# A change to a kernel

A Trainium2 kernel in raw Bass. Each change is traced through the code before it is run; then its result is given, and at the end why.

## The inputs

From the reference program:

~~~python
D_MODEL = 1024
BATCH = 1
SEQ = 256
DEPTH = 2
CHUNK = 64
N_A_LAYERS = DEPTH // 2
N_B_LAYERS = DEPTH - N_A_LAYERS
HEAD_DIM = 64
SB_HEADS = D_MODEL // HEAD_DIM
SB_BLOCK = 128
SW_Q_HEADS = D_MODEL // HEAD_DIM
SW_KV_HEADS = max(1, SW_Q_HEADS // 8)
SW_WINDOW = 128
SW_WINDOW_CHUNKS = SW_WINDOW // CHUNK
ROPE_THETA = 10000.0
N_GROUPS = 4
EXPERTS_PER_GROUP = 8
TOP_K_IN_GROUP = 2
EXPERT_FF = D_MODEL // 2
RMS_EPS = 1e-6
NEG_INF = -1e30
kernel_name = "yoco_stickbreak_swa_sink_hmoe"
_drawn_inputs = setup_inputs
def setup_inputs(seed: int = 0) -> dict:
    key = jax.random.key(seed)
    ks = jax.random.split(key, 20)
    f32 = jnp.float32
    D, NA, NB, L = D_MODEL, N_A_LAYERS, N_B_LAYERS, DEPTH
    G, Eg, F = N_GROUPS, EXPERTS_PER_GROUP, EXPERT_FF
    def nrm(k, shape, scale):
        return jax.random.normal(k, shape, f32) * scale
    def gain(k, shape):
        return 1.0 + 0.02 * jax.random.normal(k, shape, f32)
    sb_w = SB_HEADS * HEAD_DIM
    q_w = SW_Q_HEADS * HEAD_DIM
    kv_w = 2 * SW_KV_HEADS * HEAD_DIM
    return {
        "x": jax.random.normal(ks[0], (BATCH, SEQ, D), f32),
        "a_norm": gain(ks[1], (NA, D)),
        "a_w_qkv": nrm(ks[2], (NA, D, 3 * sb_w), D ** -0.5),
        "a_w_o": nrm(ks[3], (NA, sb_w, D), sb_w ** -0.5),
        "kv_norm": gain(ks[4], (D,)),
        "kv_w": nrm(ks[5], (D, kv_w), D ** -0.5),
        "b_norm": gain(ks[6], (NB, D)),
        "b_w_q": nrm(ks[7], (NB, D, q_w), D ** -0.5),
        "b_sinks": nrm(ks[8], (NB, SW_Q_HEADS), 0.5),
        "b_w_o": nrm(ks[9], (NB, q_w, D), q_w ** -0.5),
        "ffn_norm": gain(ks[10], (L, D)),
        "moe_w_group": nrm(ks[11], (L, D, G), D ** -0.5),
        "moe_b_group": nrm(ks[12], (L, G), 0.01),
        "moe_w_router": nrm(ks[13], (L, D, G, Eg), D ** -0.5),
        "moe_b_router": nrm(ks[14], (L, G, Eg), 0.01),
        "moe_w_gate": nrm(ks[15], (L, G, Eg, D, F), D ** -0.5),
        "moe_w_up": nrm(ks[16], (L, G, Eg, D, F), D ** -0.5),
        "moe_w_down": nrm(ks[17], (L, G, Eg, F, D), F ** -0.5),
        "final_norm": gain(ks[18], (D,)),
    }
def setup_inputs(seed=0):
    import zlib
    import numpy as np
    out = dict(_drawn_inputs(seed))
    spreads = {}
    factors = {'kv_norm': 3.284,
     'b_norm': 7.267,
     'b_sinks': 8.0,
     'moe_b_router': 3.561,
     'final_norm': 2.909}
    for name, (base, spread) in spreads.items():
        noise = np.random.default_rng([zlib.crc32(name.encode()), seed]).standard_normal(out[name].shape)
        drawn = base * np.exp(spread * noise) if base else spread * noise
        out[name] = __import__('jax').numpy.asarray(drawn.astype(out[name].dtype))
    for name, factor in factors.items():
        out[name] = (out[name] * factor).astype(out[name].dtype)
    return out
~~~

## The kernel

This version passes the check below. Parts that the changes do not touch are left out, as marked.

~~~python
from contextlib import ExitStack
import numpy as np
import concourse.bass as bass
from concourse import mybir
F32 = mybir.dt.float32
BF16 = mybir.dt.bfloat16
I32 = mybir.dt.int32
U32 = mybir.dt.uint32
ALU = mybir.AluOpType
ACT = mybir.ActivationFunctionType
AX = mybir.AxisListType
P = 128
SEQ, D = 256, 1024
T = SEQ // P
KD = D // P
DH = 64
HEADS = D // DH
PAIRS = HEADS // 2
KVH = 2
CHUNK = 64
NCH = SEQ // CHUNK
NG, NE = 4, 8
EXP = NG * NE
NPAD = 8
NLOG = NPAD + EXP
FF = D // 2
CAP = 32
QUAD = P // CAP
RING = 12
SLOT = 4096
SLOTS_GROUP = 3 * NE
N_A, N_B = 8, 5
WARM_START = 6
WARM_LAST = (3, 3, 3)
EPS = 1e-6
FAR = 10000.0
SCALE = DH ** -0.5
N_THR = SEQ // CAP - 1
N_GAIN = 5
A_ID = 0
A_GAIN = A_ID + P
A_REST = A_GAIN + N_GAIN * KD
A_IOTA = A_REST
A_THR = A_IOTA + CAP
A_ROUTER = A_THR + 8
A_BIAS = A_ROUTER + 2 * KD * NLOG
N_FIXED = A_BIAS + 2 * NLOG
A_TRI = N_FIXED
N_TRI = 4 * P
A_ROPE = A_TRI + N_TRI
C_COS, C_SIN, C_SINK = 0, T * DH, 2 * T * DH
N_ROPE = C_SINK + PAIRS
N_SMALL = A_ROPE + N_ROPE
SCR_A, SCR_B = 8, 4
A_AT = (0, 1, 2, 3, 4, 5, 6, 7)
B_AT = (10, 0, 1, 2, 3)
MOE_AT = (2 * (10, 11, 0, 1, 2, 3, 4, 5, 8, 9, 6, 7), 2 * (8, 9, 6, 7, 10, 11, 0, 1, 4, 5, 2, 3))
FREE_LAP = (9, 10, 11, 12, 13, 13, 14, 15, 16, 16, 17, 18)
def bc(ap, axis, n):
    shape = list(ap.shape)
    assert shape[axis] == 1
    shape[axis] = n
    return ap.broadcast_to(shape)
def in_slots(w, cols):
    w = np.asarray(w)[..., cols]
    k = w.shape[-2] // P
    return np.moveaxis(w.reshape(w.shape[:-2] + (k, P, w.shape[-1])), -3, -2)
def attention_slots(qkv, o):
    slots = [in_slots(qkv, slice(2 * D + 512 * i, 2 * D + 512 * (i + 1))) for i in range(2)]
    for i in range(4):
        cols = np.r_[256 * i:256 * (i + 1), D + 256 * i:D + 256 * (i + 1)]
        slots.append(in_slots(qkv, cols))
    slots += [in_slots(o, slice(512 * i, 512 * (i + 1))) for i in range(2)]
    return np.stack([a.reshape(P, SLOT) for a in slots])
def window_slots(kv, q, o):
    first = np.zeros((P, SLOT), np.float32)
    first[:, 0:KD * 256] = in_slots(kv, slice(0, 256)).reshape(P, -1)
    slots = [first]
    for w in (q, o):
        slots += [in_slots(w, slice(512 * i, 512 * (i + 1))).reshape(P, SLOT) for i in range(2)]
    return np.stack(slots)
def expert_slots(gate, up, down):
    both = np.stack([in_slots(gate, slice(None)), in_slots(up, slice(None))], 3)
    both = both.reshape(NG, NE, P, 2, 2, KD // 2, FF).transpose(0, 1, 4, 2, 3, 5, 6)
    last = in_slots(down, slice(None)).reshape(NG, NE, 1, P, SLOT)
    both = both.reshape(NG, NE, 2, P, SLOT)
    return np.concatenate([both, last], 2).reshape(NG * SLOTS_GROUP, P, SLOT)
# ... lines 88 to 109 left out
    half = DH // 2
# ... lines 111 to 118 left out
def build(nc, x, small_in, w_a, w_moe0, w_b, w_moe1, final_norm, out):
    w_moe = (w_moe0, w_moe1)
    ctx = ExitStack()
    with ctx:
        def sb(name, shape, dt=F32):
            return ctx.enter_context(nc.sbuf_tensor(name, shape, dt))
        def sem(name):
            return ctx.enter_context(nc.semaphore(name))
# ... lines 127 to 138 left out
        ss = sb("ss", [P, 3, T])
        npass = sb("npass", [P, 2], I32)
        cnt = sb("cnt", [P, 2])
        expo = sb("expo", [P, 1])
        ps = ctx.enter_context(nc.psum_tensor("ps", [P, 8, 512], F32))
        ident = par[:, A_ID:A_ID + P]
# ... lines 145 to 149 left out
        xg = xT
        def cutter(flat, size):
            at = [0]
            def cut(n):
                at[0] += n
                assert at[0] <= size
                return flat[:, at[0] - n:at[0]]
            return cut
        cut = cutter(ring[:, SCR_A:SCR_A + 2, :].rearrange("p b n -> p (b n)"), 2 * SLOT)
        v_rows = cut(T * D).rearrange("p (t n) -> p t n", t=T)
# ... lines 160 to 167 left out
        cut = cutter(ring[:, SCR_B:SCR_B + 2, :].rearrange("p b n -> p (b n)"), 2 * SLOT)
        q_rows = cut(T * D).rearrange("p (t n) -> p t n", t=T)
# ... lines 170 to 178 left out
            "p (t h a d) -> p t h a d", t=T, h=KVH, a=2)
        ropes = oT[:, 2:6, :].rearrange("p t n -> p (t n)").rearrange("p (b n) -> p b n", b=2)
        pT = xT[:, :, :].rearrange("p k n -> p (k n)").rearrange(
            "p (b m n) -> p b m n", b=2, m=PAIRS)
        flat_o = oT[:, :, :].rearrange("p k n -> p (k n)")
        cut = cutter(flat_o, KD * SEQ)
        yq = cut(D)
        selg = cut(T * NE * CAP).rearrange("p (t n) -> p t n", t=T)
        selT = cut(2 * T * P).rearrange("p (q t n) -> p q t n", q=2, t=T)
        tiny = cutter(flat_o, D)
        logit = tiny(T * NLOG).rearrange("p (t n) -> p t n", t=T)
        gtop8 = tiny(T * 8).rearrange("p (t n) -> p t n", t=T)
        etop8 = tiny(T * 8).rearrange("p (t n) -> p t n", t=T)
        esel = tiny(T * 8).rearrange("p (t n) -> p t n", t=T)
        goh = tiny(T * NG).rearrange("p (t n) -> p t n", t=T)
        gexp = tiny(T * NG).rearrange("p (t n) -> p t n", t=T)
        gsum = tiny(T)
        oh = tiny(2 * T * NE).rearrange("p (r t n) -> p r t n", r=2, t=T)
        prod = tiny(T * EXP).rearrange("p (t g e) -> p t g e", t=T, g=NG)
        e2 = tiny(T)
        w12 = tiny(2 * T).rearrange("p (r t) -> p r t", r=2)
        wsum = tiny(T * NE).rearrange("p (t n) -> p t n", t=T)
        msum = tiny(T * NE).rearrange("p (t n) -> p t n", t=T)
        thr = tiny(8)
        fgain = ring[:, MOE_AT[1][12], 0:D]
        flat_x = xT[:, :, :].rearrange("p k n -> p (k n)").rearrange("p (t n) -> p t n", t=T)
        acc = ps[:, 0:4, :].rearrange("p (t h) n -> p t h n", t=T)
        B_GU, B_Y, B_HT, B_SEL = 4, 5, 6, 7
        B_XG = (B_SEL, B_Y)
        first_in = sem("first_in")
        landed = [sem(f"landed{i}") for i in range(RING)]
        freed = sem("freed")
        x_in = [sem(f"x_in{t}") for t in range(T)]
# ... lines 212 to 218 left out
        squared = sem("squared")
# ... lines 220 to 270 left out
        selt_psum = sem("selt_psum")
        selt_done = sem("selt_done")
# ... lines 273 to 276 left out
        silu_done = sem("silu_done")
        hact_done = sem("hact_done")
        ht_psum = sem("ht_psum")
        ht_done = sem("ht_done")
        y_psum = sem("y_psum")
        y_act = sem("y_act")
        y_dve = sem("y_dve")
        summed = [sem(f"summed{t}") for t in range(T)]
        added = [sem(f"added{t}") for t in range(T)]
        counted = sem("counted")
        stored = sem("stored")
        block = ctx.enter_context(nc.Block())
        WO_BANKS = ((0, 1, 2, 3), (7, 2, 3, 7))
        PER = [[MOE_AT[l].count(b) for b in range(RING)] for l in range(2)]
        IN_A = [A_AT.count(b) for b in range(RING)]
        IN_B = [B_AT.count(b) for b in range(RING)]
        def slot(b):
            return ring[:, b, :]
        def wait_a(eng, i):
            eng.wait_ge(landed[A_AT[i]], 16)
        def wait_b(eng, i, its):
            b = B_AT[i]
            eng.wait_ge(landed[b], its * (16 * PER[0][b]) + 16 * (IN_A[b] + 1))
        def wait_m(eng, layer, s, its, lit):
            b = MOE_AT[layer][s]
            here = 16 * (IN_A[b] + layer * IN_B[b] + MOE_AT[layer][0:s].count(b) + 1)
            if layer == 0:
                eng.wait_ge(landed[b], lit * (16 * PER[0][b]) + here)
            else:
                eng.wait_ge(landed[b], its * (16 * PER[0][b]) + lit * (16 * PER[1][b]) + here)
        def rows_stand(eng, n, t):
            if n == 0:
                eng.wait_ge(x_in[t], 16)
            elif n % 2:
                eng.wait_ge(h_done, 4 * (n // 2) + 2 * (t + 1))
            else:
                eng.wait_ge(added[t], 2)
        def sums_stand(eng, t, its):
            eng.wait_ge(summed[t], its * 4)
        def passes(eng, layer, before, group, peel=False):
            def groups(first, r):
                with nc.Fori(first, NG, engines=[eng.engine], hint_back_edge=True) as g:
                    lit = g if r is None else eng.snap(r * NG + g)
                    group(g, eng.snap(lit + before), lit)
            if peel:
                group(0, before, 0)
                groups(1, None)
                eng.wait_ge(routed, layer + 1)
                n = eng.value_load(npass[0:1, layer:layer + 1], min_val=1, max_val=SEQ // CAP)
                with eng.If(n > 1):
                    with eng.Fori(1, n) as r:
                        groups(0, r)
                with eng.Else():
                    eng.nop()
                return n
            bound = eng.alloc_register(f"bound{layer}")
            eng.reg_mov(bound, 1)
            with nc.Fori(0, bound, engines=[eng.engine]) as r:
                groups(0, r)
                eng.wait_ge(routed, layer + 1)
                n = eng.value_load(npass[0:1, layer:layer + 1], min_val=1, max_val=SEQ // CAP)
                eng.reg_mov(bound, n)
            return n
        @block.sync
        def _(sp_):
            def load(b, src, its=0, used=0, n=SLOT):
                if isinstance(its, int):
                    if its * SLOTS_GROUP + used:
                        sp_.wait_ge(freed, its * SLOTS_GROUP + used)
                else:
                    sp_.wait_ge(freed, its * SLOTS_GROUP + used)
                sp_.dma_start(slot(b)[:, 0:n], src[:, 0:n]).then_inc(landed[b], 16)
            sp_.dma_start(h[:, 0, :], x[0, 0:P, :]).then_inc(x_in[0], 16)
            sp_.dma_start(par[:, 0:A_REST], small_in[:, 0:A_REST]).then_inc(const_in, 16)
            sp_.dma_start(h[:, 1, :], x[0, P:2 * P, :]).then_inc(x_in[1], 16)
            half = SLOT // 2
            sp_.dma_start(slot(0)[:, 0:half], w_a[0, :, 0:half]).then_inc(first_in, 16)
            sp_.dma_start(slot(0)[:, half:SLOT], w_a[0, :, half:SLOT]).then_inc(landed[0], 16)
            load(1, w_a[1])
            sp_.dma_start(tri, small_in[:, A_TRI:A_TRI + N_TRI]).then_inc(tri_in, 16)
            sp_.dma_start(par[:, A_REST:N_FIXED], small_in[:, A_REST:N_FIXED]).then_inc(params_in, 16)
            for i in range(2, N_A):
                load(A_AT[i], w_a[i])
            def load_group(layer, g, its, lit):
                for s in range(SLOTS_GROUP):
                    used = s + 1
                    if layer == 1:
                        used = FREE_LAP[s] if isinstance(lit, int) and s < RING else s + 1 + N_B + 1
                    src = w_moe[layer][bass.ds(g * SLOTS_GROUP + s, 1)].rearrange("a p n -> (a p) n")
                    load(MOE_AT[layer][s], src, its, used)
            def load_layer(layer, before):
                return passes(sp_, layer, before,
                              lambda g, its, lit: load_group(layer, g, its, lit), peel=True)
            n1 = load_layer(0, 0)
            its = sp_.snap(n1 * NG)
            for i in range(N_B):
                load(B_AT[i], w_b[i], its, MOE_AT[0].index(B_AT[i]) + 1, KD * 256 if i == 0 else SLOT)
                if i == 2:
                    sp_.wait_ge(freed, its * SLOTS_GROUP + MOE_AT[0].index(SCR_B + 1) + 1)
                    sp_.dma_start(angles_sinks, small_in[:, A_ROPE:N_SMALL]).then_inc(rope_in, 16)
            n2 = load_layer(1, its)
            sp_.wait_ge(freed, sp_.snap((n1 + n2) * NG) * SLOTS_GROUP + N_B + 1 + 1)
            sp_.dma_start(fgain, bc(final_norm.rearrange("(a n) -> a n", a=1), 0, P)
                          ).then_inc(fgain_in, 16)
            for i in range(2 * T):
                t, r = i // 2, slice(D // 2 * (i % 2), D // 2 * (i % 2 + 1))
                sp_.wait_ge(out_done, i + 1)
                sp_.dma_start(out[0, P * t:P * (t + 1), r], h[:, t, r]).then_inc(stored, 16)
            sp_.wait_ge(stored, 16 * 2 * T)
        @block.gpsimd
        def _(pool):
# ... lines 388 to 392 left out
            def norm(n):
                for t in range(T):
                    pool.wait_ge(squared, T * n + t + 1)
                    one = slice(t, t + 1)
                    nc.gpsimd.tensor_scalar(ss[:, 1, one], ss[:, 0, one], 1.0 / D, EPS, ALU.mult, ALU.add
# ... lines 398 to 401 left out
            def free(done, count):
                pool.wait_ge(done, count)
                pool.sem_inc(freed, 1)
            def free_experts(layer, before):
                pool.wait_ge(counted, layer + 1)
                nc.gpsimd.tensor_copy(npass[:, layer:layer + 1], cnt[:, 1:2]).then_inc(routed, 1)
                def free_group(g, it, lit):
                    for e in range(NE):
                        for done in (gu_half, gu_psum, y_psum):
                            free(done, it * NE + (e + 1))
                return passes(pool, layer, before, free_group)
# ... lines 413 to 422 left out
            nc.gpsimd.tensor_copy(counting[:, 0, :], strict)
            nc.gpsimd.tensor_scalar(counting[:, 1, :], nones, -1.0, None, ALU.mult).then_inc(prepared, 1)
            pool.wait_ge(prepared, 1)
            for i in range(2):
# ... lines 427 to 449 left out
            norm(4)
        @block.scalar
        def _(act):
            after_attention = ps[:, 5:7, :].rearrange("p b n -> p (b n)")
            def square(n, t, its=None):
                rows = h[:, t, :]
                if n == 4:
                    sums_stand(act, t, its)
                    rows = acc[:, t, :, :].rearrange("p h n -> p (h n)")
                else:
                    rows_stand(act, n, t)
                if n in (1, 3) and t:
                    act.wait_ge(squared, T * n + t)
                unread = (v_rows[:, t, :], after_attention, q_rows[:, t, :], after_attention,
                          flat_x[:, t, :])[n]
                nc.scalar.activation(unread, rows, ACT.Square,
                                     accum_out=ss[:, 0, t:t + 1]).then_inc(squared, 1)
            def store_transposed(n, t, gains):
                act.wait_ge(xt_psum, T * n + t + 1)
                for gi, dst in gains:
                    src = ps[:, 2 * t, :].rearrange("p (k q) -> p k q", k=4)
                    if gi is None:
                        last = nc.scalar.activation(dst[:, 0:4, P * t:P * (t + 1)], src, ACT.Copy)
                        continue
                    for k in range(4):
                        last = nc.scalar.activation(dst[:, k, P * t:P * (t + 1)], src[:, k, :], ACT.Copy,
                                                    scale=gain[:, gi, k:k + 1])
                last.then_inc(xt_act, 1)
            nc.scalar.memzero(idx8[:, 0, 0, 0:1]).then_inc(y_act, 1)
            for t in range(T):
                square(0, t)
# ... lines 481 to 484 left out
            def qk_store(m):
                act.wait_ge(qk_psum, m + 1)
                b = m % 2
                if m >= 2:
                    act.wait_ge(z_psum, m - 1)
                nc.scalar.activation(qT[:, b, :], ps[:, b, 0:SEQ], ACT.Copy, scale=SCALE)
                nc.scalar.activation(kT[:, b, :], ps[:, b, SEQ:2 * SEQ], ACT.Copy).then_inc(qk_done, 1)
            def exp_w(m):
                act.wait_ge(arg_done, m + 1)
                nc.scalar.activation(wA[:, m % 2, :, :], wA[:, m % 2, :, :], ACT.Exp).then_inc(w_done, 1)
# ... lines 495 to 513 left out
            def moe(layer, before):
                gi = 1 + 3 * layer
                for t in range(T):
                    square(1 + 2 * layer, t)
                    store_transposed(1 + 2 * layer, t, [(None, xT)])
                act.wait_ge(gsub_done, 2 * layer + 1)
                nc.scalar.activation(gexp[:, :, :], gexp[:, :, :], ACT.Exp).then_inc(gexp_done, 1)
                act.wait_ge(gsub_done, 2 * layer + 2)
                nc.scalar.activation(e2, e2, ACT.Exp).then_inc(gexp_done, 1)
                def group(g, it, lit):
                    for k in range(KD):
                        act.wait_ge(xg_psum, it * KD + (k + 1))
                        nc.scalar.activation(xg[:, k, :], ps[:, B_XG[k % 2], 0:NE * CAP], ACT.Copy,
                                             scale=gain[:, gi, k:k + 1]).then_inc(xg_done, 1)
                    for e in range(NE):
                        b = e % 2
                        if e == 1:
                            act.wait_ge(selt_psum, it + 1)
                            nc.scalar.activation(selT.rearrange("p q t n -> p (q t n)"), ps[:, B_SEL, :],
                                                 ACT.Copy).then_inc(selt_done, 1)
                        act.wait_ge(gu_psum, it * NE + (e + 1))
                        nc.scalar.activation(sil[:, b, :], ps[:, B_GU, 0:P], ACT.Silu
                                             ).then_inc(silu_done, 1)
                        act.wait_ge(ht_psum, it * NE + (e + 1))
                        nc.scalar.activation(hT[:, b, :], ps[:, B_HT, 0:P], ACT.Copy).then_inc(ht_done, 1)
                        act.wait_ge(y_psum, it * NE + (e + 1))
                        r0 = CAP * (e % QUAD)
                        for c in (2, 3):
                            last = nc.scalar.activation(
                                yq[r0:r0 + CAP, 256 * c:256 * (c + 1)],
                                ps[CAP * c:CAP * (c + 1), B_Y, 0:256], ACT.Copy)
                        last.then_inc(y_act, 1)
                return passes(act, layer, before, group)
            n1 = moe(0, 0)
            its = act.snap(n1 * NG)
            for t in range(T):
                sums_stand(act, t, its)
                nc.scalar.activation(h[:, t, 0:D // 2], acc[:, t, 0, :], ACT.Copy).then_inc(added[t], 1)
            for t in range(T):
                store_transposed(2, t, [(2, xTkv), (3, xT)])
            for t in range(T):
                square(2, t)
            act.wait_ge(zeroed, 2)
            def store_q(i):
                act.wait_ge(qt_psum, i + 1)
                t, m0 = i // 2, 4 * (i % 2)
                nc.scalar.activation(qbd[0:DH, m0:m0 + 4, :, 0, :],
                                     ps[0:DH, i, :].rearrange("p (m c q) -> p m c q", m=4, c=2),
                                     ACT.Copy, scale=SCALE).then_inc(qt_act, 1)
            def exp_scores(c):
                b = c % 2
# ... lines 565 to 600 left out
        def _(dve):
            chain = [0]
            def link(ins):
                chain[0] += 1
                ins.then_inc(vchain, 1)
                dve.wait_ge(vchain, chain[0])
            def mark(ins):
                chain[0] += 1
                ins.then_inc(vchain, 1)
                return chain[0]
            V = nc.vector
            def store_transposed(n, gains):
                for t in range(T):
                    dve.wait_ge(xt_psum, T * n + t + 1)
                    for gi, dst in gains:
                        src = ps[:, 2 * t + 1, :].rearrange("p (k q) -> p k q", k=4)
                        d = dst[:, 4:8, P * t:P * (t + 1)]
                        if gi is None:
                            last = V.tensor_copy(d, src)
                        else:
                            last = V.tensor_tensor(d, src, bc(gain[:, gi, 4:8].unsqueeze(2), 2, P), ALU.mult)
                    last.then_inc(xt_dve, 1)
            V.memset(cnt[:, :], 0.0).then_inc(y_dve, 1)
            for t in range(T):
                dve.wait_ge(rstd_done, t + 1)
                V.tensor_scalar(v_rows[:, t, :], h[:, t, :], ss[:, 2, t:t + 1], None, ALU.mult
                                ).then_inc(xn_done, 1)
            dve.wait_ge(const_in, 16)
            store_transposed(0, [(0, xT)])
            for i in range(4):
                t, half = i % 2, i // 2
                dve.wait_ge(v_psum, i + 1)
                V.tensor_copy(v_rows[:, t, 512 * half:512 * (half + 1)], ps[:, 4 + i, :]).then_inc(v_done, 1)
            dve.wait_ge(params_in, 16)
            dve.wait_ge(tri_in, 16)
            def both(c):
                return bc(c.unsqueeze(1), 1, 2)
# ... lines 638 to 666 left out
            def add_attention(layer, i):
                r = slice(512 * (i % 2), 512 * (i % 2 + 1))
                dve.wait_ge(wo_psum, 4 * layer + i + 1)
                V.tensor_tensor(h[:, i // 2, r], h[:, i // 2, r], ps[:, WO_BANKS[layer][i], :], ALU.add
                                ).then_inc(h_done, 1)
            for i in range(4):
                add_attention(0, i)
            def spread(x3, n):
                return bc(x3, 2, n)
            def route(layer):
# ... lines 677 to 713 left out
                dve.wait_ge(gexp_done, 2 * layer + 2)
                dve.wait_ge(vchain, summed)
                product = mark(V.scalar_tensor_tensor(out=w12[:, 0, :], in0=e2, scalar=1.0, in1=gsum,
                                                      op0=ALU.add, op1=ALU.mult))
# ... lines 718 to 721 left out
                def per_group(dst, x3):
                    return V.tensor_tensor(dst.rearrange("p t (g e) -> p t g e", g=NG),
                                           bc(goh[:, :, :].unsqueeze(3), 3, NE),
                                           bc(x3.unsqueeze(2), 2, NG), ALU.mult)
# ... lines 726 to 746 left out
                V.tensor_scalar(thr[:, 0:N_THR], par[:, A_THR:A_THR + N_THR], cnt[:, 0:1], 1.0,
                                ALU.is_lt, ALU.add, accum_out=cnt[:, 1:2]).then_inc(counted, 1)
                dve.wait_ge(vchain, placed)
            def moe(layer, before):
                store_transposed(1 + 2 * layer, [(None, xT)])
                route(layer)
                def group(g, it, lit):
                    cols = bass.ds(g * NE, NE)
                    def by_expert(rows):
                        return rows.rearrange("p (e s) -> p e s", e=NE)
                    def chosen_rows():
                        for t in range(T):
                            last = V.tensor_tensor(by_expert(selg[:, t, :]), bc(iota.unsqueeze(1), 1, NE),
                                                   bc(rank[:, t, cols].unsqueeze(2), 2, CAP), ALU.is_equal)
                        return last
                    chosen_rows().then_inc(sel_done, 1)
                    dve.wait_ge(sel_done, it * 2 + 1)
                    for t in range(T):
                        last = V.tensor_scalar(selg[:, t, :], selg[:, t, :], ss[:, 2, t:t + 1], None,
                                               ALU.mult)
                    last.then_inc(selg_done, 1)
                    dve.wait_ge(xg_psum, it * KD + KD)
                    chosen_rows().then_inc(sel_done, 1)
                    dve.wait_ge(sel_done, it * 2 + 2)
                    for t in range(T):
                        last = V.tensor_tensor(by_expert(selg[:, t, :]), by_expert(selg[:, t, :]),
                                               bc(tokw[:, t, cols].unsqueeze(2), 2, CAP), ALU.mult)
                    last.then_inc(selw_done, 1)
                    V.tensor_scalar(rank[:, :, cols], rank[:, :, cols], float(-CAP), None, ALU.add)
                    for e in range(NE):
                        b = e % 2
                        dve.wait_ge(silu_done, it * NE + (e + 1))
                        V.tensor_tensor(sil[:, b, :], sil[:, b, :], ps[:, B_GU, P:2 * P], ALU.mult
                                        ).then_inc(hact_done, 1)
                        dve.wait_ge(y_psum, it * NE + (e + 1))
                        r0 = CAP * (e % QUAD)
                        for c in (0, 1):
                            last = V.tensor_copy(yq[r0:r0 + CAP, 256 * c:256 * (c + 1)],
                                                 ps[CAP * c:CAP * (c + 1), B_Y, 0:256])
                        last.then_inc(y_dve, 1)
                return passes(dve, layer, before, group)
            n1 = moe(0, 0)
            its = dve.snap(n1 * NG)
            for t in range(T):
                sums_stand(dve, t, its)
                V.tensor_copy(h[:, t, D // 2:D], acc[:, t, 1, :]).then_inc(added[t], 1)
            store_transposed(2, [(2, xTkv), (3, xT)])
            def rope(dst, src, tmp, t, nh):
                hd = DH // 2
                for o, i, c0, c in ((dst, src, C_COS, slice(0, DH)),
                                    (tmp[:, :, 0:hd], src[:, :, hd:DH], C_SIN, slice(0, hd)),
                                    (tmp[:, :, hd:DH], src[:, :, 0:hd], C_SIN, slice(hd, DH))):
                    angles = angles_sinks[:, c0 + DH * t + c.start:c0 + DH * t + c.stop]
                    last = V.scalar_tensor_tensor(out=o, in0=i, scalar=ss[:, 2, t:t + 1],
                                                  in1=bc(angles.unsqueeze(1), 1, nh),
                                                  op0=ALU.mult, op1=ALU.mult)
                return last
# ... lines 804 to 811 left out
            def store_q(i):
                dve.wait_ge(qt_psum, i + 1)
                t, m0 = i // 2, 4 * (i % 2)
                V.tensor_scalar(qbd[DH:P, m0:m0 + 4, :, 1, :],
                                ps[DH:P, i, :].rearrange("p (m c q) -> p m c q", m=4, c=2),
                                SCALE, None, ALU.mult).then_inc(qt_dve, 1)
            def scored(c):
                b = 2 - 2 * (c % 2)
                w = CHUNK if c == 0 else 2 * CHUNK
                return ps[:, b:b + 2, :].rearrange("p x (m k) -> p (x m) k", m=4)[:, :, 0:w], w
# ... lines 822 to 830 left out
            def normalise(c):
                b = c % 2
                _, w = scored(c)
                dve.wait_ge(p_exp, c + 1)
                link(V.tensor_tensor(sumB[:, b, :], sumB[:, b, :], esB[:, b, :], ALU.add))
                link(V.reciprocal(sumB[:, b, :], sumB[:, b, :]))
                V.tensor_tensor(pB[:, b, :, 0:w], pB[:, b, :, 0:w],
                                bc(sumB[:, b, :].unsqueeze(2), 2, w), ALU.mult).then_inc(p_done, 1)
            def store_o(c):
                dve.wait_ge(ob_psum, c + 1)
                V.tensor_copy(oT[:, :, CHUNK * c:CHUNK * (c + 1)],
                              ps[:, 6, :].rearrange("p (m q) -> p m q", m=PAIRS)).then_inc(ob_done, 1)
# ... lines 843 to 882 left out
            for i in range(1, 4):
                add_attention(1, i)
            moe(1, its)
            dve.wait_ge(fgain_in, 16)
            for t in range(T):
                dve.wait_ge(rstd_done, T * 4 + t + 1)
                for half in range(2):
                    r = slice(D // 2 * half, D // 2 * (half + 1))
                    V.scalar_tensor_tensor(out=h[:, t, r], in0=acc[:, t, half, :], scalar=ss[:, 2, t:t + 1],
                                           in1=fgain[:, r], op0=ALU.mult, op1=ALU.mult
                                           ).then_inc(out_done, 1)
        @block.tensor
        def _(pe):
            MM = nc.tensor.matmul
            def warm(bank, count):
                for _ in range(count):
                    MM(ps[:, bank, 2 * P:4 * P], ident, par[:, 0:2 * P], start=True, stop=True)
            def transpose_rows(n):
                src = v_rows if n == 0 else h
                for t in range(T):
                    if n == 0:
                        pe.wait_ge(xn_done, t + 1)
                    else:
                        rows_stand(pe, n, t)
                    for k in range(KD):
                        last = nc.tensor.transpose(ps[:, 2 * t + k // 4, P * (k % 4):P * (k % 4 + 1)],
                                                   src[:, t, P * k:P * (k + 1)], ident)
                    last.then_inc(xt_psum, 1)
            def xt_stands(n, t):
                pe.wait_ge(xt_act, T * n + t + 1)
                pe.wait_ge(xt_dve, T * n + t + 1)
            pe.wait_ge(zeroed, 1)
            for _ in range(WARM_START):
                MM(ps[:, 7, 0:SEQ], qT[:, 0, 0:P], qT[:, 0, :], start=True, stop=True)
            pe.wait_ge(const_in, 16)
            transpose_rows(0)
# ... lines 919 to 947 left out
            for i in range(PAIRS + 3):
# ... lines 949 to 966 left out
                if 0 <= i - 1 < PAIRS:
# ... lines 968 to 970 left out
                    if m < 2:
                        pe.wait_ge(v_done, 2 * b + 2 if b == 0 else 4)
                    else:
                        pe.wait_ge(arg_done, m - 1)
# ... lines 975 to 1027 left out
            def moe(layer, before):
                transpose_rows(1 + 2 * layer)
                pe.wait_ge(prepared, 1)
                for t in range(T):
                    xt_stands(1 + 2 * layer, t)
                    for k in range(KD):
                        last = MM(ps[:, 4, 64 * t:64 * t + NLOG], xT[:, k, P * t:P * (t + 1)],
                                  wr[:, layer, k, :], start=k == 0, stop=k == KD - 1)
                last.then_inc(lg_psum, 1)
                def start_sums(t):
                    for half in range(2):
                        MM(acc[:, t, half, :], ident, h[:, t, D // 2 * half:D // 2 * (half + 1)], start=True,
                           stop=False, skip_group_check=True)
                start_sums(0)
                pe.wait_ge(member_done, layer + 1)
                for t in range(T + 1):
                    for u in range(min(t + 1, T)):
                        last = MM(ps[:, 5, EXP * t:EXP * (t + 1)], counting[:, 0 if u == t else 1, :],
                                  member[:, u, :], start=u == 0, stop=u == min(t, T - 1))
                last.then_inc(rank_psum, 1)
                start_sums(1)
                def combine(it, q):
                    pe.wait_ge(y_act, it * NE + (QUAD * (q + 1) + 1))
                    pe.wait_ge(y_dve, it * NE + (QUAD * (q + 1) + 1))
                    if q == 0:
                        pe.wait_ge(selt_done, it + 1)
                    for i in range(4):
                        t, half = i // 2, i % 2
                        MM(acc[:, t, half, :], selT[:, q, t, :], yq[:, 512 * half:512 * (half + 1)],
                           start=False, stop=False, skip_group_check=True).then_inc(summed[t], 1)
                def group(g, it, lit):
                    pe.wait_ge(selg_done, it + 1)
                    def gather(ks):
                        for k in ks:
                            if k >= 2:
                                pe.wait_ge(xg_done, it * KD + (k - 1))
                            for t in range(T):
                                last = MM(ps[:, B_XG[k % 2], 0:NE * CAP], h[:, t, P * k:P * (k + 1)],
                                          selg[:, t, :], start=t == 0, stop=t == T - 1)
                            last.then_inc(xg_psum, 1)
                    def gate_up(e, half):
                        s = 3 * e + half
                        wait_m(pe, layer, s, before, lit)
                        w = slot(MOE_AT[layer][s]).rearrange("p (u k f) -> p u k f", u=2, k=4)
                        for k in range(4):
                            for j in range(4):
                                kk = 4 * half + k
                                last = MM(ps[CAP * j:CAP * (j + 1), B_GU, 0:2 * P].rearrange(
                                              "p (u f) -> p u f", u=2),
                                          xg[:, kk, CAP * e:CAP * (e + 1)],
                                          w[:, :, k, P * j:P * (j + 1)],
                                          start=kk == 0, stop=kk == KD - 1, skip_group_check=True)
                        last.then_inc(gu_psum if half else gu_half, 1)
                    def keep_warm(e, i):
                        if e == NE - 1:
                            warm(B_SEL, WARM_LAST[i])
                    gather(range(KD // 2))
                    pe.wait_ge(xg_done, it * KD + KD // 2)
                    gate_up(0, 0)
                    gather(range(KD // 2, KD))
                    def transpose_shares():
                        pe.wait_ge(selw_done, it + 1)
                        for q in range(2):
                            for t in range(T):
                                last = nc.tensor.transpose(ps[:, B_SEL, P * (2 * q + t):P * (2 * q + t + 1)],
                                                           selg[:, t, P * q:P * (q + 1)], ident)
                        last.then_inc(selt_psum, 1)
                    pe.wait_ge(xg_done, it * KD + KD)
                    for e in range(NE):
                        b = e % 2
                        if e == 1:
                            transpose_shares()
                        if e:
                            keep_warm(e, 0)
                            gate_up(e, 0)
                            keep_warm(e, 1)
                        gate_up(e, 1)
                        if e == QUAD:
                            combine(it, 0)
                        pe.wait_ge(hact_done, it * NE + (e + 1))
                        nc.tensor.transpose(ps[:, B_HT, 0:P], sil[:, b, :], ident).then_inc(ht_psum, 1)
                        pe.wait_ge(ht_done, it * NE + (e + 1))
                        pe.wait_ge(y_act, it * NE + (e + 1))
                        pe.wait_ge(y_dve, it * NE + (e + 1))
                        keep_warm(e, 2)
                        wait_m(pe, layer, 3 * e + 2, before, lit)
                        w = slot(MOE_AT[layer][3 * e + 2]).rearrange("p (j n) -> p j n", j=4)
                        for j in range(4):
                            for c in range(4):
                                last = MM(ps[CAP * c:CAP * (c + 1), B_Y, 0:256],
                                          hT[:, b, CAP * j:CAP * (j + 1)],
                                          w[:, j, 256 * c:256 * (c + 1)],
                                          start=j == 0, stop=j == 3, skip_group_check=True)
                        last.then_inc(y_psum, 1)
                    combine(it, 1)
                return passes(pe, layer, before, group)
            n1 = moe(0, 0)
            its = pe.snap(n1 * NG)
            transpose_rows(2)
            def project_q(i, k0=0, k1=KD):
                t, half = i // 2, i % 2
# ... lines 1129 to 1235 left out
def kernel(**inputs):
# ... lines 1237 to 1251 left out
    args = [nc.dram_tensor(n, a.shape, mybir.dt.from_np(a.dtype), kind="ExternalInput").ap()
            for n, a in arrays.items()]
    args.append(nc.dram_tensor("out_0", (1, SEQ, D), F32, kind="ExternalOutput").ap())
# ... lines 1255 to 1258 left out
~~~

## The check

Each version is built for the chip and then run in the instruction-level simulator with its race detector on. The run must end, and the outputs must be finite and agree with the reference within bounds. A version can fail by a data race, a semaphore race, a deadlock, NaN or inf, wrong values, a read of memory that it has not written, or a refusal by the build. The simulator fills memory that was never written with NaN and refuses most reads of bytes that still belong to an earlier tile.

## Change 1, to the kernel above

~~~diff
--- before.py
+++ after.py
@@ -182,10 +182,10 @@
             "p (b m n) -> p b m n", b=2, m=PAIRS)
         flat_o = oT[:, :, :].rearrange("p k n -> p (k n)")
         cut = cutter(flat_o, KD * SEQ)
-        yq = cut(D)
         selg = cut(T * NE * CAP).rearrange("p (t n) -> p t n", t=T)
-        selT = cut(2 * T * P).rearrange("p (q t n) -> p q t n", q=2, t=T)
-        tiny = cutter(flat_o, D)
+        selT = cut(2 * T * P).rearrange("p (x t n) -> p x t n", x=2, t=T)
+        yq = cut(D // 4)
+        tiny = cutter(flat_o[:, D:2 * D], D)
         logit = tiny(T * NLOG).rearrange("p (t n) -> p t n", t=T)
         gtop8 = tiny(T * 8).rearrange("p (t n) -> p t n", t=T)
         etop8 = tiny(T * 8).rearrange("p (t n) -> p t n", t=T)
@@ -202,7 +202,7 @@
         thr = tiny(8)
         fgain = ring[:, MOE_AT[1][12], 0:D]
         flat_x = xT[:, :, :].rearrange("p k n -> p (k n)").rearrange("p (t n) -> p t n", t=T)
-        acc = ps[:, 0:4, :].rearrange("p (t h) n -> p t h n", t=T)
+        acc = ps[:, 0:4, :].rearrange("p c (t n) -> p t c n", t=T)
         B_GU, B_Y, B_HT, B_SEL = 4, 5, 6, 7
         B_XG = (B_SEL, B_Y)
         first_in = sem("first_in")
@@ -280,8 +280,7 @@
         ht_done = sem("ht_done")
         y_psum = sem("y_psum")
         y_act = sem("y_act")
-        y_dve = sem("y_dve")
-        summed = [sem(f"summed{t}") for t in range(T)]
+        summed = sem("summed")
         added = [sem(f"added{t}") for t in range(T)]
         counted = sem("counted")
         stored = sem("stored")
@@ -304,6 +303,8 @@
                 eng.wait_ge(landed[b], lit * (16 * PER[0][b]) + here)
             else:
                 eng.wait_ge(landed[b], its * (16 * PER[0][b]) + lit * (16 * PER[1][b]) + here)
+        def quarters(rows, t, half):
+            return rows[:, t, D // 2 * half:D // 2 * (half + 1)].rearrange("p (c n) -> p c n", c=2)
         def rows_stand(eng, n, t):
             if n == 0:
                 eng.wait_ge(x_in[t], 16)
@@ -311,8 +312,8 @@
                 eng.wait_ge(h_done, 4 * (n // 2) + 2 * (t + 1))
             else:
                 eng.wait_ge(added[t], 2)
-        def sums_stand(eng, t, its):
-            eng.wait_ge(summed[t], its * 4)
+        def sums_stand(eng, its):
+            eng.wait_ge(summed, its * NE)
         def passes(eng, layer, before, group, peel=False):
             def groups(first, r):
                 with nc.Fori(first, NG, engines=[eng.engine], hint_back_edge=True) as g:
@@ -453,15 +454,16 @@
             after_attention = ps[:, 5:7, :].rearrange("p b n -> p (b n)")
             def square(n, t, its=None):
                 rows = h[:, t, :]
+                unread = (v_rows[:, t, :], after_attention, q_rows[:, t, :], after_attention,
+                          flat_x[:, t, :])[n]
                 if n == 4:
-                    sums_stand(act, t, its)
-                    rows = acc[:, t, :, :].rearrange("p h n -> p (h n)")
+                    sums_stand(act, its)
+                    rows = acc[:, t, :, :]
+                    unread = unread.rearrange("p (c n) -> p c n", c=4)
                 else:
                     rows_stand(act, n, t)
                 if n in (1, 3) and t:
                     act.wait_ge(squared, T * n + t)
-                unread = (v_rows[:, t, :], after_attention, q_rows[:, t, :], after_attention,
-                          flat_x[:, t, :])[n]
                 nc.scalar.activation(unread, rows, ACT.Square,
                                      accum_out=ss[:, 0, t:t + 1]).then_inc(squared, 1)
             def store_transposed(n, t, gains):
@@ -527,9 +529,9 @@
                                              scale=gain[:, gi, k:k + 1]).then_inc(xg_done, 1)
                     for e in range(NE):
                         b = e % 2
-                        if e == 1:
-                            act.wait_ge(selt_psum, it + 1)
-                            nc.scalar.activation(selT.rearrange("p q t n -> p (q t n)"), ps[:, B_SEL, :],
+                        if e % 2:
+                            act.wait_ge(selt_psum, it * (NE // 2) + (e // 2 + 1))
+                            nc.scalar.activation(selT.rearrange("p x t n -> p (x t n)"), ps[:, B_SEL, :],
                                                  ACT.Copy).then_inc(selt_done, 1)
                         act.wait_ge(gu_psum, it * NE + (e + 1))
                         nc.scalar.activation(sil[:, b, :], ps[:, B_GU, 0:P], ACT.Silu
@@ -537,18 +539,13 @@
                         act.wait_ge(ht_psum, it * NE + (e + 1))
                         nc.scalar.activation(hT[:, b, :], ps[:, B_HT, 0:P], ACT.Copy).then_inc(ht_done, 1)
                         act.wait_ge(y_psum, it * NE + (e + 1))
-                        r0 = CAP * (e % QUAD)
-                        for c in (2, 3):
-                            last = nc.scalar.activation(
-                                yq[r0:r0 + CAP, 256 * c:256 * (c + 1)],
-                                ps[CAP * c:CAP * (c + 1), B_Y, 0:256], ACT.Copy)
-                        last.then_inc(y_act, 1)
+                        nc.scalar.activation(yq, ps[:, B_Y, 0:D // 4], ACT.Copy).then_inc(y_act, 1)
                 return passes(act, layer, before, group)
             n1 = moe(0, 0)
             its = act.snap(n1 * NG)
             for t in range(T):
-                sums_stand(act, t, its)
-                nc.scalar.activation(h[:, t, 0:D // 2], acc[:, t, 0, :], ACT.Copy).then_inc(added[t], 1)
+                sums_stand(act, its)
+                nc.scalar.activation(quarters(h, t, 0), acc[:, t, 0:2, :], ACT.Copy).then_inc(added[t], 1)
             for t in range(T):
                 store_transposed(2, t, [(2, xTkv), (3, xT)])
             for t in range(T):
@@ -620,7 +617,7 @@
                         else:
                             last = V.tensor_tensor(d, src, bc(gain[:, gi, 4:8].unsqueeze(2), 2, P), ALU.mult)
                     last.then_inc(xt_dve, 1)
-            V.memset(cnt[:, :], 0.0).then_inc(y_dve, 1)
+            V.memset(cnt[:, :], 0.0)
             for t in range(T):
                 dve.wait_ge(rstd_done, t + 1)
                 V.tensor_scalar(v_rows[:, t, :], h[:, t, :], ss[:, 2, t:t + 1], None, ALU.mult
@@ -778,18 +775,12 @@
                         dve.wait_ge(silu_done, it * NE + (e + 1))
                         V.tensor_tensor(sil[:, b, :], sil[:, b, :], ps[:, B_GU, P:2 * P], ALU.mult
                                         ).then_inc(hact_done, 1)
-                        dve.wait_ge(y_psum, it * NE + (e + 1))
-                        r0 = CAP * (e % QUAD)
-                        for c in (0, 1):
-                            last = V.tensor_copy(yq[r0:r0 + CAP, 256 * c:256 * (c + 1)],
-                                                 ps[CAP * c:CAP * (c + 1), B_Y, 0:256])
-                        last.then_inc(y_dve, 1)
                 return passes(dve, layer, before, group)
             n1 = moe(0, 0)
             its = dve.snap(n1 * NG)
             for t in range(T):
-                sums_stand(dve, t, its)
-                V.tensor_copy(h[:, t, D // 2:D], acc[:, t, 1, :]).then_inc(added[t], 1)
+                sums_stand(dve, its)
+                V.tensor_copy(quarters(h, t, 1), acc[:, t, 2:4, :]).then_inc(added[t], 1)
             store_transposed(2, [(2, xTkv), (3, xT)])
             def rope(dst, src, tmp, t, nh):
                 hd = DH // 2
@@ -886,10 +877,12 @@
             dve.wait_ge(fgain_in, 16)
             for t in range(T):
                 dve.wait_ge(rstd_done, T * 4 + t + 1)
+                if t == 0:
+                    dve.wait_ge(squared, T * 4 + T)
                 for half in range(2):
-                    r = slice(D // 2 * half, D // 2 * (half + 1))
-                    V.scalar_tensor_tensor(out=h[:, t, r], in0=acc[:, t, half, :], scalar=ss[:, 2, t:t + 1],
-                                           in1=fgain[:, r], op0=ALU.mult, op1=ALU.mult
+                    gains = fgain[:, D // 2 * half:D // 2 * (half + 1)].rearrange("p (c n) -> p c n", c=2)
+                    V.scalar_tensor_tensor(out=quarters(h, t, half), in0=acc[:, t, 2 * half:2 * half + 2, :],
+                                           scalar=ss[:, 2, t:t + 1], in1=gains, op0=ALU.mult, op1=ALU.mult
                                            ).then_inc(out_done, 1)
         @block.tensor
         def _(pe):
@@ -1035,8 +1028,8 @@
                                   wr[:, layer, k, :], start=k == 0, stop=k == KD - 1)
                 last.then_inc(lg_psum, 1)
                 def start_sums(t):
-                    for half in range(2):
-                        MM(acc[:, t, half, :], ident, h[:, t, D // 2 * half:D // 2 * (half + 1)], start=True,
+                    for c in range(4):
+                        MM(acc[:, t, c, :], ident, h[:, t, D // 4 * c:D // 4 * (c + 1)], start=t == 0,
                            stop=False, skip_group_check=True)
                 start_sums(0)
                 pe.wait_ge(member_done, layer + 1)
@@ -1046,15 +1039,15 @@
                                   member[:, u, :], start=u == 0, stop=u == min(t, T - 1))
                 last.then_inc(rank_psum, 1)
                 start_sums(1)
-                def combine(it, q):
-                    pe.wait_ge(y_act, it * NE + (QUAD * (q + 1) + 1))
-                    pe.wait_ge(y_dve, it * NE + (QUAD * (q + 1) + 1))
-                    if q == 0:
-                        pe.wait_ge(selt_done, it + 1)
-                    for i in range(4):
-                        t, half = i // 2, i % 2
-                        MM(acc[:, t, half, :], selT[:, q, t, :], yq[:, 512 * half:512 * (half + 1)],
-                           start=False, stop=False, skip_group_check=True).then_inc(summed[t], 1)
+                def combine(it, e):
+                    pe.wait_ge(selt_done, it * (NE // 2) + (e // 2 + 1))
+                    pe.wait_ge(y_act, it * NE + (e + 2))
+                    for t in range(T):
+                        for c in range(4):
+                            r = slice(CAP * c, CAP * (c + 1))
+                            last = MM(acc[:, t, c, :], selT[r, e % 2, t, :], yq[r, :], start=False,
+                                      stop=False, skip_group_check=True)
+                    last.then_inc(summed, 1)
                 def group(g, it, lit):
                     pe.wait_ge(selg_done, it + 1)
                     def gather(ks):
@@ -1080,35 +1073,37 @@
                         last.then_inc(gu_psum if half else gu_half, 1)
                     def keep_warm(e, i):
                         if e == NE - 1:
-                            warm(B_SEL, WARM_LAST[i])
+                            warm(B_HT, WARM_LAST[i])
                     gather(range(KD // 2))
                     pe.wait_ge(xg_done, it * KD + KD // 2)
                     gate_up(0, 0)
                     gather(range(KD // 2, KD))
-                    def transpose_shares():
+                    def transpose_shares(e0):
                         pe.wait_ge(selw_done, it + 1)
-                        for q in range(2):
+                        for x in range(2):
                             for t in range(T):
-                                last = nc.tensor.transpose(ps[:, B_SEL, P * (2 * q + t):P * (2 * q + t + 1)],
-                                                           selg[:, t, P * q:P * (q + 1)], ident)
+                                at = P * (T * x + t)
+                                for c in range(4):
+                                    last = MM(ps[CAP * c:CAP * (c + 1), B_SEL, at:at + P],
+                                              selg[:, t, CAP * (e0 + x):CAP * (e0 + x + 1)], ident,
+                                              start=True, stop=True, skip_group_check=True)
                         last.then_inc(selt_psum, 1)
                     pe.wait_ge(xg_done, it * KD + KD)
                     for e in range(NE):
                         b = e % 2
-                        if e == 1:
-                            transpose_shares()
+                        if e % 2:
+                            transpose_shares(e - 1)
                         if e:
                             keep_warm(e, 0)
                             gate_up(e, 0)
                             keep_warm(e, 1)
                         gate_up(e, 1)
-                        if e == QUAD:
-                            combine(it, 0)
+                        if e:
+                            combine(it, e - 1)
                         pe.wait_ge(hact_done, it * NE + (e + 1))
                         nc.tensor.transpose(ps[:, B_HT, 0:P], sil[:, b, :], ident).then_inc(ht_psum, 1)
                         pe.wait_ge(ht_done, it * NE + (e + 1))
                         pe.wait_ge(y_act, it * NE + (e + 1))
-                        pe.wait_ge(y_dve, it * NE + (e + 1))
                         keep_warm(e, 2)
                         wait_m(pe, layer, 3 * e + 2, before, lit)
                         w = slot(MOE_AT[layer][3 * e + 2]).rearrange("p (j n) -> p j n", j=4)
@@ -1119,7 +1114,7 @@
                                           w[:, j, 256 * c:256 * (c + 1)],
                                           start=j == 0, stop=j == 3, skip_group_check=True)
                         last.then_inc(y_psum, 1)
-                    combine(it, 1)
+                    combine(it, NE - 1)
                 return passes(pe, layer, before, group)
             n1 = moe(0, 0)
             its = pe.snap(n1 * NG)
~~~

### Trace

1. Hunks in the diff's order.
 - `flat_o` layout: selg 0:512, selT 512:1024, yq 1024:1280, `tiny` in 1024:2048.
 - `acc`: bank c (0 to 3), columns 256t to 256t+256. Before, t owned banks 2t and 2t+1.
 - Semaphores: `y_dve` goes, `summed` becomes one semaphore, `sums_stand` waits `its * NE`; `quarters` is new.
 - ACT: `square(4)` uses 3-D operands; selT is copied at every odd e; yq by one copy; `h` half 0 from banks 0, 1.
 - DVE: memset loses its increment, yq copies go, `h` half 1 comes from banks 2, 3, and the final scaling gains a wait on `squared`.
 - PE: `start_sums` over four banks with `start=t == 0`, `combine` per expert, `transpose_shares` per pair by matmul, warm-ups in B_HT.

2. Space and aliasing in `flat_o`. The cuts total 512 + 512 + 256 = 1280 of 2048. `tiny` sums 80+16+16+16+8+8+2+32+64+2+4+16+16+8 = 288 of 1024. Does yq overwrite live route scratch? ACT first writes yq after `act.wait_ge(y_psum, ...)`, which follows `hact_done` from DVE, which issues after all of `route`. `ropes` (512:1536) now meets selT and yq, but DVE passes `sums_stand` first, when every combine has ended. Both close.

3. PSUM bits in `acc`. `start_sums(0)` with start=True clears the bits of all of banks 0 to 3, then fills columns 0:256. `start_sums(1)` has start=False on columns 256:512, whose bits are then clear. The Trainium skill, on PSUM, says such a matmul overwrites and sets the bits. The transposes that used the banks before have been read, since `xt_stands` is awaited for both t before the logits. The sums start from `h` correctly.

4. Values of `combine`. `transpose_shares(e0)` writes selgᵀ [32,128] to partitions 32c at columns 128(2x+t), four copies; selT flattens as x, t, n, which agrees. yq rows 32c to 32c+31 hold y columns 256c to 256c+255. The product adds to acc[:, t, c, :], the same columns of `h` as `start_sums`. Do different row tiles share a bank? Row tile c writes only bank c, so the skill's warning about row tiles in one bank is not met.

5. selT and B_SEL by trips, it = 0. e=1: PE transposes pair 0 (`selt_psum` 1), ACT copies (`selt_done` 1), `combine(0)` awaits 1 and `y_act` 2 (memzero 1 plus expert 0). e=2: `combine(1)` awaits `selt_done` 1, `y_act` 3. e=3: B_SEL is rewritten after that wait of 1; ACT's second copy awaits `selt_psum` 2, issued behind `combine(1)` on PE, and matmuls complete in order. Last: `combine(7)` awaits `selt_done` 4 and `y_act` 9. At it=1 the first awaits are 5 and 10. The next gather into B_SEL and B_Y follows those waits. No gap here.

6. yq, B_Y and warm-ups. ACT writes yq for e after `y_psum` e+1, which PE raises behind `combine(e-1)`. The y matmul of e awaits `y_act` e+1, the copy of e-1. Warm-ups at e=7 write B_HT: `ht_done` 7 was awaited at e=6, and the third warm-up stands behind `ht_done` 8. Ordered.

7. The removed DVE `y_psum` wait. Could the next `chosen_rows` overwrite selg while PE still transposes pair (6,7)? DVE's last wait is `silu_done` 8, raised after `gu_psum` 8, which PE raises behind `transpose_shares(6)`. It closes. The `rank` update is likewise behind `hact_done` 7, which PE awaited before those matmuls.

8. `summed`: eight increments per group, `its * NE` awaited. With 4 groups it is 32. `summed` inside `route` is a local name. The count agrees.

9. Final scaling. ACT's `square(4, 1)` reads banks 0 to 3, now shared with t=0. DVE adds `dve.wait_ge(squared, T * 4 + T)` = 10 = 5·2, reached without DVE. Ordered.

10. The same sharing at the end of layer 0. ACT copies t=0 from banks 0, 1 columns 0:256, raising added[0]; then t=1 from banks 0, 1 columns 256:512 (`acc[:, t, 0:2, :]`), raising added[1]. DVE does the same in banks 2, 3. Who writes those banks next? PE runs `transpose_rows(2)`; for t=0 `rows_stand` awaits only `added[t]` ≥ 2, with t=0. Then `ps[:, 2 * t + k // 4, P * (k % 4):P * (k % 4 + 1)]` fills bank 0 (k=0..3) and bank 1 (k=4..7), all 512 columns.

11. Is ACT's t=1 read ordered before that write? Its only increment is added[1], which PE awaits only at t=1, behind the eight t=0 transposes. `sums_stand` was met before both copies and orders nothing here. No diff hunk touches `transpose_rows` or `rows_stand`. k=2, 3 write bank 0 columns 256:512, exactly bytes of acc[:, 1, 0, :]; k=6, 7 do so in bank 1. Before the change t=1 lay in banks 2 and 3, so added[0] covered banks 0 and 1 wholly. Now PE write and ACT read of the same bytes, and the same bank and quadrants, are unordered. The skill also calls a PE write beside an ACT read in one bank and quadrant a collision.

12. DVE's side: its t=1 read is of banks 2 and 3, which PE writes only after added[1] reaches 2, so that half is ordered.

13. Weighing: the counts, row tiles and aliases hold. One fault stands, and it is in straight-line code run once on every schedule: ACT's t=1 copy out of banks 0 and 1 against PE's t=0 transposes into them. Wrong values could follow from it, but the race detector should name the pair first. The forecast is a data race.

Verdict before the run: it fails with a data race (chance of passing: 4 in 100).

### Result

The version failed with a data race.

~~~text
PsumBankConflict: PSUM bank conflict (core 0): PE WRITE(ps) and the earlier Activation READ(ps) both use PSUM bank 0, partitions 0-31, and nothing orders them: the earlier instruction is Activation instruction #211 and engine PE is only synchronized with Activation instructions through #210.
Prior Instruction I-1830 : ACT Activation wait:S[summed]>=R[Activation_tmp_1825] out=[dt.float32@h_set+1024:[[2048, 128], [1, 512]]] in=[dt.float32@ps_set+256:[[4096, 128], [512, 2], [1, 256]], 0, 1, 0] func=ActivationFunctionType.Copy  update:S[added1]++1
Current Instruction I-3837 :  PE Matmult wait:S[added0]>=2 out=[dt.float32@ps_set:[[4096, 128], [1, 128]]] in=[dt.float32@par_set:[[928, 128], [1, 128]], dt.float32@h_set:[[2048, 128], [1, 128]]] start_tensor_calc=True stop_tensor_calc=True is_transpose=True tile_size=(128, 128) tile_position=(0, 0) 
~~~

## Trying a fix

Steps 10 and 11 of the trace found this fault. I-1830 is the ACT copy for t=1 that raises `added1` and reads from `ps_set+256`; I-3837 is the first t=0 transpose, which awaits only `added0` >= 2 and writes bank 0.

~~~diff
--- before.py
+++ after.py
@@ -898,4 +898,6 @@
                     else:
                         rows_stand(pe, n, t)
+                        if n == 2 and t == 0:
+                            pe.wait_ge(added[1], 2)
                     for k in range(KD):
                         last = nc.tensor.transpose(ps[:, 2 * t + k // 4, P * (k % 4):P * (k % 4 + 1)],
~~~

Before its first transpose into bank 0, PE now awaits both increments of `added[1]`, so every copy out of `acc` is behind it. Those copies wait only for `summed`, already raised by PE, and for no transpose, so no deadlock arises. No count or space changes. The final scaling already has its own wait on `squared`. What remains is a fault in layer 1 or in values that this race hid; recounting the combines shows none. Chance of passing: 88 in 100.

The patched version passed the check.

The run confirms that the added wait orders the reported pair and that no other failure shows; the patched version was not run on a chip. The patch cures the fault. It gives up the overlap of the t=0 transposes with both t=1 copies, although DVE's copy reads only banks 2 and 3, which those transposes do not write. The shared-bank layout of the change stays whole, and no other printed place needs mending.

## Why change 1 failed

The rule comes from the message and the Trainium skill's PSUM page: two engines that use one bank and quadrant must be ordered, even at disjoint columns. In the earlier kernel t=1 lay in banks 2 and 3, so `added[0]` covered every read of banks 0 and 1. A chip would be harmed if the two overlap: that page gives an error and wrong read data, and later transposes overwrite the very columns being copied (not run).

The trace in hindsight. The forecast was right. Steps 10 and 11 decided it, and they hold. The first reported pair is k=0, at columns disjoint from the read; step 11's bank-and-quadrant remark covers it, while its same-byte overlap comes with k=2.

Step 7 is false in "The `rank` update is likewise behind `hact_done` 7" for the update of the group whose shares PE is transposing. DVE issues that group's `rank` update before its expert loop, hence before `hact_done` 1; PE reads `selg`, not `rank`. The closure for `selg` stands.

Step 8 rests on the partly omitted `route` for `summed` being local there.

The patched version passed with one more wait on `added[1]` before the t=0 transposes, which bears out that the release of banks 0 and 1 was what was missing.

To carry over. When a change moves the data of several tiles from separate PSUM banks into shared ones, recheck each per-tile semaphore that releases a bank for reuse: the other tiles' accesses in that bank and quadrant by another engine must be ordered before the reuse too, by that semaphore or by another wait.
